# A change to a kernel

A Trainium2 kernel in Tile. Each change is traced through the code before it is run; then its result is given, and at the end why.

## The inputs

From the reference program:

~~~python
D_MODEL = 1024
BATCH = 1
SEQ = 1024
DEPTH = 1
PLE_DIM = 256
N_BRANCH = 4
BRANCH_W = D_MODEL // N_BRANCH
N_IN_BLOCKS = 10
CONV_A_WIDTH = 3
ATT_HEADS = 4
ATT_HEAD_DIM = BRANCH_W // ATT_HEADS
DSW_GROUPS = ((128, 1), (512, 4), (2048, 16))
SGU_CHUNK = 128
SGU_GROUPS = 4
CONF_KERNEL = 31
FFN_HIDDEN = -(-8 * D_MODEL // (3 * 256)) * 256
EPS = 1e-6
kernel_name = 'hybrid_parallel_gated_mixers'
_first_inputs = setup_inputs
_narrow_inputs = setup_inputs
~~~

The reference program's inputs, by name, type and shape:

~~~text
x: float32 [1, 1024, 1024]
p: float32 [1, 1, 1024, 256]
g_mix: float32 [1, 1024]
w_in: float32 [1, 1024, 2560]
conv_a: float32 [1, 3, 256]
sgu_ln_g: float32 [1, 256]
sgu_ln_b: float32 [1, 256]
sgu_w: float32 [1, 4, 128, 128]
sgu_b: float32 [1, 4, 128]
conf_dw: float32 [1, 31, 256]
conf_ln_g: float32 [1, 256]
conf_ln_b: float32 [1, 256]
w_branch: float32 [1, 4, 256, 1024]
w_merge_gate: float32 [1, 4, 1024, 1024]
w_out: float32 [1, 1024, 1024]
g_ffn: float32 [1, 1024]
w_ffn_in: float32 [1, 1024, 5632]
w_ffn_out: float32 [1, 2816, 1024]
g_ple: float32 [1, 1024]
w_ple_gate: float32 [1, 1024, 1024]
w_ple_proj: float32 [1, 256, 1024]
g_final: float32 [1024]
~~~

## The kernel

This version passes the check below.

~~~python
import math
from contextlib import ExitStack
import concourse.bass as bass
import concourse.tile as tile
from concourse import mybir
from concourse._compat import with_exitstack
F32 = mybir.dt.float32
F32R = mybir.dt.float32r
AF = mybir.ActivationFunctionType
ALU = mybir.AluOpType
P = 128
S = 1024
D = 1024
KD = D // P
NB = S // P
HID = 2816
NJ = HID // P
CA = 3
CK = 31
EPS = 1e-6
NEG = 3.0e38
CHUNKS = (2, 4, 4, 4, 4, 4)
ORDER = (0, 1, 2, 3)
PIECES = ((0, 768), (768, 256))
V_GMIX, V_GFFN, V_GPLE, V_GFIN = 0, 8, 16, 24
V_CA = 32
V_CK = V_CA + 2 * CA
V_LNG = V_CK + 2 * CK
V_LNB = V_LNG + 2
V_END = V_LNB + 2
@with_exitstack
def mixers_kernel(ctx, tc, xT, pT, vec, mask, sgu_ln, sgu_wT, sgu_b, w_in, w_tok, w_gate, w_br, w_out,
                  w_fi, w_fo, w_pg, w_pp, outT):
    nc = tc.nc
    const = ctx.enter_context(tc.tile_pool(name="const", bufs=1))
    xp = ctx.enter_context(tc.tile_pool(name="xp", bufs=16))
    wp = ctx.enter_context(tc.tile_pool(name="wp", bufs=2))
    gp = ctx.enter_context(tc.tile_pool(name="gp", bufs=1))
    sm = ctx.enter_context(tc.tile_pool(name="sm", bufs=4))
    psg = ctx.enter_context(tc.tile_pool(name="psg", bufs=2, space=bass.MemoryType.PSUM))
    psa = ctx.enter_context(tc.tile_pool(name="psa", bufs=2, space=bass.MemoryType.PSUM))
    SLOTS = {"T": 4, "sg": 2, "at": 5, "vt": 2, "mk": 1, "sc": 1, "Y0": 4, "YA": 4, "YC": 4, "Y2": 4, "rs": 1}
    BIG = ("at",) * 5 + ("vt",) * 2 + ("sc",)
    def T(name, dt=F32, w=S, tag="T"):
        return gp.tile([P, w], dt, tag=tag, name=name, padded_shape=[P, S], bufs=SLOTS[tag])
    def M(name, k):
        return T(name, tag=BIG[k])
    turn = {"n": 0, "cycle": ("g", "g", "s")}
    def G(name):
        tag = turn["cycle"][turn["n"] % len(turn["cycle"])]
        turn["n"] += 1
        return psg.tile([P, S], F32, tag=tag, name=name, bufs=2 if tag == "g" else 1)
    def A(name):
        return psa.tile([P, 512], F32, tag="a", name=name)
    vs = const.tile([P, V_END], F32, name="vs")
    nc.scalar.dma_start(vs, vec)
    epst = const.tile([P, 1], F32, name="epst")
    nc.vector.memset(epst, EPS)
    onesf = const.tile([P, P], F32, name="onesf")
    nc.vector.memset(onesf, 1.0)
    onesr = const.tile([P, P], F32R, name="onesr")
    nc.scalar.copy(onesr, onesf)
    ident = const.tile([P, P], F32, name="ident")
    nc.gpsimd.affine_select(ident, onesf, pattern=[[-1, P]], compare_op=ALU.is_equal, fill=0.0,
                            base=0, channel_multiplier=1)
    def load_w(name, ap, n=S):
        out = []
        piece = min(n, 512)
        for c in range(0, n, piece):
            raw = wp.tile([P, piece], F32, tag=f"wr{piece}", name=f"{name}r{c}", bufs=2 if piece == 256 else 3)
            nc.sync.dma_start(raw, ap[:, c:c + piece] if len(ap.shape) == 2 else ap)
            hi = wp.tile([P, piece], F32R, tag=f"wh{piece}", name=f"{name}h{c}", bufs=2 if piece == 256 else 3)
            lo = wp.tile([P, piece], F32R, tag=f"wl{piece}", name=f"{name}l{c}", bufs=2 if piece == 256 else 3)
            nc.scalar.copy(hi, raw)
            nc.vector.tensor_sub(lo, raw, hi.bitcast(F32))
            out += [(hi[:, j:j + P], lo[:, j:j + P]) for j in range(0, piece, P)]
        return out
    def mm_k(ps, w, act, first, last, cols=(0, 512), width=S):
        wh, wl = w
        ah, al = act
        for i, (ww, aa) in enumerate(((wh, ah), (wh, al), (wl, ah))):
            for c in cols:
                e = min(c + 512, width)
                nc.tensor.matmul(ps[:, c:e], ww, aa[:, c:e], start=(first and i == 0), stop=(last and i == 2))
    def gemm(ps, w, acts):
        n = len(acts)
        for k in range(n):
            mm_k(ps, w[k], acts[k], k == 0, k == n - 1)
    class Norm:
        def __init__(self, name, gcol, alloc):
            self.name, self.gcol, self.parts, self.acc, self.alloc = name, gcol, [], None, alloc
        def add(self, k, x, cuts=((0, S),)):
            g = vs[:, self.gcol + k:self.gcol + k + 1]
            hi, lo = self.alloc(f"{self.name}h{k}", k), self.alloc(f"{self.name}l{k}", k)
            for c, w in cuts:
                nc.scalar.activation(hi[:, c:c + w], x[:, c:c + w], AF.Copy, scale=g)
                nc.vector.scalar_tensor_tensor(lo[:, c:c + w], x[:, c:c + w], g, hi[:, c:c + w].bitcast(F32),
                                               ALU.mult, ALU.subtract)
            self.parts.append((hi, lo))
            sq = T(f"{self.name}sq{k}")
            nc.scalar.activation(sq, x, AF.Square)
            if k == 0:
                self.acc = sq
            else:
                nc.vector.tensor_add(self.acc, self.acc, sq)
        def rstd(self):
            return rsqrt_sum(self.name, self.acc, 1.0 / D, tag="rs")[0]
    def rsqrt_col(name, accs, scale, nb):
        ps = A(name + "ss")
        for b in range(nb):
            for i, t in enumerate(accs):
                nc.tensor.matmul(ps[:, b:b + 1], t[:, b * P:(b + 1) * P], onesf[:, 0:1], start=(i == 0),
                                 stop=(i == len(accs) - 1))
        sr = sm.tile([P, nb], F32, tag="sr", name=name + "sr", bufs=2, padded_shape=[P, NB])
        nc.scalar.activation(sr, ps[:, :nb], AF.Sqrt, bias=epst, scale=scale)
        nc.vector.reciprocal(sr, sr)
        return sr
    def rsqrt_sum(name, acc, scale, w=S, tag="T"):
        nb = w // P
        sr = rsqrt_col(name, [acc], scale, nb)
        parts = sm.tile([P, 2, nb], F32R, tag="srp", name=name + "srp", bufs=2, padded_shape=[P, 2, NB])
        nc.vector.tensor_copy(parts[:, 0, :], sr)
        nc.vector.tensor_sub(parts[:, 1, :], sr, parts[:, 0, :].bitcast(F32))
        dg = [T(f"{name}dg{i}", F32R, w) for i in range(2)]
        for i in range(2):
            nc.vector.tensor_mul(dg[i].rearrange("p (b c) -> p b c", c=P),
                                 ident.unsqueeze(1).to_broadcast([P, nb, P]),
                                 parts[:, i, :].bitcast(F32).unsqueeze(2).to_broadcast([P, nb, P]))
        r = T(name + "r", F32, w, tag)
        for c in range(0, w, 512):
            n = min(512, w - c)
            ps = A(name + f"ps{c}")
            for i in range(2):
                nc.tensor.matmul(ps[:, :n], onesr, dg[i][:, c:c + n], start=(i == 0), stop=(i == 1))
            nc.scalar.copy(r[:, c:c + n], ps[:, :n])
        return r, sr
    def X(name, k=0):
        return xp.tile([P, S], F32R, tag="x", name=name)
    def Y(name, k):
        return T(name, F32R, S, ("Y0", "YA", "YC", "Y2")[k // 2])
    first = (18, 16, 6)
    ps1 = {i: G(f"pj{i}") for i in first}
    w1 = {}
    for n, i in enumerate(first):
        w1[i] = [T(f"w1{hl}{i}", F32R, S, "Y0" if n < 2 else "YA") for hl in "hl"]
    n1 = Norm("n1", V_GMIX, X)
    def w_first(k, i):
        raw = wp.tile([P, 512], F32, tag="wr512", name=f"w1r{i}{k}", bufs=3)
        nc.sync.dma_start(raw, w_in[i, :, k * P:k * P + 512])
        hi, lo = (t[:, k * P:k * P + 512] for t in w1[i])
        nc.scalar.copy(hi, raw)
        nc.vector.tensor_sub(lo, raw, hi.bitcast(F32))
    def mm_first(k):
        for i in first:
            mm_k(ps1[i], [t[:, k * P:(k + 1) * P] for t in w1[i]], n1.parts[k], k == 0, k == KD - 1)
    for k in range(KD):
        xt = M(f"x{k}", k)
        cuts = ((0, 512), (512, 512)) if k == 0 else ((0, S),)
        for n, (c, w) in enumerate(cuts):
            nc.sync.dma_start(xt[:, c:c + w], xT[k * P:(k + 1) * P, c:c + w])
            if k == 0 and n == 0:
                w_first(k, first[0])
        if k % 4 == 0:
            for i in first[1 if k == 0 else 0:]:
                w_first(k, i)
        n1.add(k, xt, cuts)
        if k < KD - 3:
            mm_first(k)
    acts = n1.parts
    rs, rtok = rsqrt_sum("n1", n1.acc, 1.0 / D, tag="rs")
    rt = sm.tile([P, NB], F32, tag="rt", name="rt", bufs=1)
    nc.vector.tensor_copy(rt, rtok)
    for k in range(KD - 3, KD):
        mm_first(k)
    maskt = T("maskt", tag="mk")
    nc.sync.dma_start(maskt, mask)
    def proj_tile(i):
        if i in ps1:
            return ps1[i]
        w = load_w(f"wi{i}", w_in[i])
        ps = G(f"pj{i}")
        gemm(ps, w, acts)
        return ps
    def proj_tok(name, w_t, outs):
        for half in range(2):
            ps = [G(f"{name}{half}{j}") for j in range(2)]
            for c in range(4):
                raw = wp.tile([P, 512], F32, tag="wr512", name=f"{name}r{half}{c}", bufs=3)
                nc.sync.dma_start(raw, w_t[:, c * 512:(c + 1) * 512])
                hi = wp.tile([P, 512], F32R, tag="wh512", name=f"{name}h{half}{c}", bufs=3)
                lo = wp.tile([P, 512], F32R, tag="wl512", name=f"{name}l{half}{c}", bufs=3)
                nc.scalar.copy(hi, raw)
                nc.vector.tensor_sub(lo, raw, hi.bitcast(F32))
                for j in range(4):
                    for kk in range(2):
                        k = 2 * c + kk
                        wh, wl = hi[:, kk * 256:(kk + 1) * 256], lo[:, kk * 256:(kk + 1) * 256]
                        o = ps[j // 2][:, (j % 2) * 512:(j % 2) * 512 + 256]
                        b = half * 4 + j
                        ah, al = (t[:, b * P:(b + 1) * P] for t in acts[k])
                        nc.tensor.matmul(o, ah, wh, start=(k == 0), stop=False)
                        nc.tensor.matmul(o, ah, wl, start=False, stop=False)
                        nc.tensor.matmul(o, al, wh, start=False, stop=(k == KD - 1))
            for j in range(4):
                b = half * 4 + j
                nc.vector.tensor_scalar(outs[b], ps[j // 2][:, (j % 2) * 512:(j % 2) * 512 + 256], rt[:, b:b + 1],
                                        None, ALU.mult)
    def conv_tap(acc, y, col, taps, j):
        wj = vs[:, col + j:col + j + 1]
        d = taps - 1 - j
        if d == 0:
            nc.vector.tensor_scalar(acc, y, wj, None, ALU.mult)
        else:
            nc.vector.scalar_tensor_tensor(acc[:, d:], y[:, :S - d], wj, acc[:, d:], ALU.mult, ALU.add)
    cv, cy = [], []
    def conf_gate(ct):
        ps = proj_tile(18 + ct)
        sg = T(f"cg{ct}")
        nc.vector.tensor_mul(sg, ps, rs)
        nc.scalar.activation(sg, sg, AF.Sigmoid)
        ps = proj_tile(16 + ct)
        y = T(f"cy{ct}", tag="YC")
        nc.vector.tensor_mul(y, ps, rs)
        nc.vector.tensor_mul(y, y, sg)
        cy.append(y)
        acc = T(f"cacc{ct}", tag="YC")
        conv_tap(acc, y, V_CK + ct * CK, CK, CK - 1)
        cv.append(acc)
    vtok = [T(f"vt{i}", tag="vt") for i in range(2)]
    def qk(ct):
        qs, kd = [], []
        kl = None
        for nm, i in (("q", 6 + ct), ("k", 8 + ct)):
            ps = proj_tile(i)
            t = T(f"{nm}{ct}")
            if nm == "q":
                nc.vector.scalar_tensor_tensor(t, ps, -(64.0 ** -0.5), rs, ALU.mult, ALU.mult)
                for h in range(2):
                    a, b = slice(h * 64, h * 64 + 64), slice(64 - h * 64, 128 - h * 64)
                    d = T(f"qs{ct}{h}", F32R, S, "at")
                    nc.scalar.copy(d[a, :], t[a, :])
                    nc.vector.tensor_sub(d[b, :], t[a, :], d[a, :].bitcast(F32))
                    qs.append(d)
            else:
                nc.vector.tensor_mul(t, ps, rs)
                kl = T(f"kl{ct}", F32R, S, "at")
                for h in range(2):
                    a, b = slice(h * 64, h * 64 + 64), slice(64 - h * 64, 128 - h * 64)
                    d = T(f"kd{ct}{h}", F32R, S, "at")
                    nc.scalar.copy(d[a, :], t[a, :])
                    nc.scalar.copy(d[b, :], t[a, :])
                    nc.vector.tensor_sub(kl[a, :], t[a, :], d[a, :].bitcast(F32))
                    kd.append(d)
        return qs, kd, kl
    yb = [[T(f"yb{ct}{hl}", F32R, S, "Y0") for hl in "hl"] for ct in range(2)]
    prs = [T(f"pr{i}", tag="Y2") for i in range(2)]
    pts = [T(f"pt{i}", tag="Y2") for i in range(2)]
    def attend(ct, qs, kd, kl):
        for b in range(NB):
            L = (b + 1) * P
            rl = sm.tile([P, 2, 64], F32, tag="rl", name=f"rl{ct}{b}", bufs=2)
            for h in range(2):
                a = slice(h * 64, h * 64 + 64)
                sc = psg.tile([P, S], F32, tag="s", name=f"sc{ct}{b}{h}", bufs=1)
                q = qs[h][:, b * P:(b + 1) * P]
                for c in range(0, L, 512):
                    n = min(512, L - c)
                    nc.tensor.matmul(sc[:, c:c + n], q, kd[h][:, c:c + n], start=True, stop=False)
                    nc.tensor.matmul(sc[:, c:c + n], q[a, :], kl[a, c:c + n], start=False, stop=True)
                pr, pt = prs[h], pts[h]
                nm = sm.tile([P, 1], F32, tag="nm", name=f"nm{ct}{b}{h}")
                ls = sm.tile([P, 1], F32, tag="ls", name=f"ls{ct}{b}{h}")
                nc.vector.tensor_tensor_reduce(out=pr[:, :L], in0=sc[:, :L], in1=maskt[:, S - L:], scale=1.0,
                                               scalar=NEG, op0=ALU.add, op1=ALU.min, accum_out=nm)
                nc.scalar.activation(pr[:, :L], pr[:, :L], AF.Exp, bias=nm, scale=-1.0, accum_out=ls)
                nc.vector.reciprocal(ls, ls)
                nc.vector.tensor_copy(rl[:, h, :], ls.to_broadcast([P, 64]))
                for c in range(0, L, 512):
                    n = min(512, L - c)
                    pa = A(f"ptp{ct}{b}{h}{c}")
                    for j in range(n // P):
                        nc.tensor.transpose(pa[:, j * P:(j + 1) * P], pr[:, c + j * P:c + (j + 1) * P], ident)
                    nc.scalar.copy(pt[:, c:c + n], pa[:, :n])
            po = A(f"po{ct}{b}")
            for j in range(b + 1):
                for h in range(2):
                    hc = (j % 4) * 256 + ct * P + h * 64
                    nc.tensor.matmul(po[h * 64:h * 64 + 64, :P], vtok[j // 4][:, hc:hc + 64],
                                     pts[h][:, j * P:(j + 1) * P], start=(j == 0), stop=(j == b))
            pa = A(f"rT{ct}{b}")
            nc.tensor.transpose(pa[:, :P], rl.rearrange("p h c -> p (h c)"), ident)
            rb = sm.tile([P, P], F32, tag="rb", name=f"rb{ct}{b}", bufs=2)
            nc.scalar.copy(rb, pa[:, :P])
            nc.vector.tensor_mul(rb, rb, po[:, :P])
            hi, lo = (t[:, b * P:(b + 1) * P] for t in yb[ct])
            nc.scalar.copy(hi, rb)
            nc.vector.tensor_sub(lo, rb, hi.bitcast(F32))
    conf_gate(0)
    at0 = qk(0)
    proj_tok("vp", w_tok[0], [vtok[b // 4][:, (b % 4) * 256:(b % 4 + 1) * 256] for b in range(NB)])
    conf_gate(1)
    turn["cycle"] = ("g",)
    attend(0, *at0)
    attend(1, *qk(1))
    def parts(name, t, tag):
        if tag == "X":
            hi, lo = X(name + "h"), X(name + "l")
        else:
            hi, lo = T(name + "h", F32R, S, tag), T(name + "l", F32R, S, tag)
        nc.scalar.copy(hi, t)
        nc.vector.tensor_sub(lo, t, hi.bitcast(F32))
        return hi, lo
    ya = []
    for ct in range(2):
        ps = proj_tile(2 + ct)
        ac = T(f"ac{ct}")
        nc.vector.tensor_mul(ac, ps, rs)
        ps = proj_tile(4 + ct)
        ax = T(f"ax{ct}")
        nc.vector.tensor_mul(ax, ps, rs)
        nc.vector.tensor_mul(ax, ax, ac)
        for j in reversed(range(CA)):
            conv_tap(ac, ax, V_CA + ct * CA, CA, j)
        ps = proj_tile(ct)
        nc.vector.tensor_mul(ax, ps, rs)
        nc.vector.tensor_mul(ax, ax, ac)
        ya.append(parts(f"ya{ct}", ax, "YA"))
    lnb = sm.tile([P, 2, 256], F32, tag="lnb", name="lnb", bufs=1)
    nc.sync.dma_start(lnb, sgu_ln.partition_broadcast(P))
    sgc = T("sgc", F32, 6 * P, "sc").rearrange("p (g c) -> p g c", c=P)
    bsg, wst = sgc[:, 0:2, :], sgc[:, 2:6, :]
    for g in range(4):
        nc.sync.dma_start(bsg[(g % 2) * 64:(g % 2) * 64 + 64, g // 2, :], sgu_b[g].partition_broadcast(64))
    nc.sync.dma_start(wst, sgu_wT)
    nc.gpsimd.affine_select(wst, wst, pattern=[[0, 4], [1, P]], compare_op=ALU.is_ge, fill=0.0, base=0,
                            channel_multiplier=-1)
    svt = [T(f"svt{i}", tag="sg") for i in range(2)]
    proj_tok("sp", w_tok[1], [svt[b // 4][:, (b % 4) * 256:(b % 4 + 1) * 256] for b in range(NB)])
    st = sm.tile([P, NB, 6], F32, tag="st", name="st", bufs=1)
    mv = sm.tile([P, NB, 2], F32, tag="mv", name="mv", bufs=1)
    for b in range(NB):
        v = svt[b // 4][:, (b % 4) * 256:(b % 4 + 1) * 256]
        nc.vector.bn_stats(st[:, b, :], v)
        nc.vector.bn_aggr(mv[:, b, :], st[:, b, :])
    sr = sm.tile([P, NB], F32, tag="svr", name="svr", bufs=1)
    nc.scalar.activation(sr, mv[:, :, 1], AF.Sqrt, bias=epst, scale=1.0)
    nc.vector.reciprocal(sr, sr)
    for b in range(NB):
        v = svt[b // 4][:, (b % 4) * 256:(b % 4 + 1) * 256]
        nc.vector.tensor_scalar(v, v, mv[:, b, 0:1], sr[:, b:b + 1], ALU.subtract, ALU.mult)
    for t in svt:
        tv = t.rearrange("p (b c) -> p b c", c=256)
        nc.vector.tensor_mul(tv, tv, lnb[:, 0:1, :].to_broadcast([P, 4, 256]))
        nc.vector.tensor_add(tv, tv, lnb[:, 1:2, :].to_broadcast([P, 4, 256]))
    yc = []
    for ct in range(2):
        ps = proj_tile(12 + ct)
        u = T(f"su{ct}")
        nc.vector.tensor_mul(u, ps, rs)
        t = T(f"sy{ct}")
        for half in range(2):
            mx = A(f"mx{ct}{half}")
            for j in range(4):
                for g2 in range(2):
                    g = 2 * ct + g2
                    nc.tensor.matmul(mx[g2 * 64:g2 * 64 + 64, j * P:(j + 1) * P],
                                     svt[half][:, j * 256 + g * 64:j * 256 + (g + 1) * 64],
                                     wst[:, g, :], start=True, stop=True)
            nc.vector.tensor_add(t[:, half * 512:(half + 1) * 512].rearrange("p (b c) -> p b c", c=P),
                                 mx.rearrange("p (b c) -> p b c", c=P),
                                 bsg[:, ct:ct + 1, :].to_broadcast([P, 4, P]))
        nc.vector.tensor_mul(t, t, u)
        yc.append(parts(f"yc{ct}", t, "Y2"))
    taps = [(ct, j) for j in reversed(range(CK - 1)) for ct in range(2)]
    def conf_norm():
        csum = T("csum")
        nc.vector.tensor_add(csum, cv[0], cv[1])
        for c in (0, 512):
            mu = A(f"cmu{c}")
            nc.tensor.matmul(mu, onesf, csum[:, c:c + 512], start=True, stop=True)
            for ct in range(2):
                y = cv[ct][:, c:c + 512]
                nc.vector.scalar_tensor_tensor(y, mu, -1.0 / 256, y, ALU.mult, ALU.add)
        sq0, sq1 = T("csq0"), T("csq1")
        nc.scalar.activation(sq0, cv[0], AF.Square)
        nc.scalar.activation(sq1, cv[1], AF.Square)
        nc.vector.tensor_add(sq0, sq0, sq1)
        cr = rsqrt_sum("cln", sq0, 1.0 / 256)[0]
        for ct in range(2):
            nc.vector.tensor_mul(cv[ct], cv[ct], cr)
            t = T(f"cs{ct}")
            nc.scalar.activation(t, cv[ct], AF.Silu, bias=vs[:, V_LNB + ct:V_LNB + ct + 1],
                                 scale=vs[:, V_LNG + ct:V_LNG + ct + 1])
            yd.append(parts(f"yd{ct}", t, "YC"))
    yd = []
    ys = (ya, yb, yc, yd)
    turn["cycle"] = ("g", "g", "s")
    mgs = []
    for br in ORDER:
        for m in range(KD):
            w = load_w(f"wg{m}{br}", w_gate[br, m])
            ps = G(f"gt{m}{br}")
            gemm(ps, w, acts)
            sg = T(f"sg{m}{br}", tag="sg")
            nc.vector.tensor_mul(sg, ps, rs)
            nc.scalar.activation(sg, sg, AF.Sigmoid)
            pb = G(f"br{m}{br}")
            gemm(pb, load_w(f"wb{m}{br}", w_br[m, :, br * 256:(br + 1) * 256], 256), ys[br])
            if br == ORDER[0]:
                mgs.append(M(f"mg{m}", m))
                done = nc.vector.tensor_mul(mgs[m], sg, pb)
            else:
                nc.vector.tensor_mul(sg, sg, pb)
                done = nc.vector.tensor_add(mgs[m], mgs[m], sg)
            with tc.issue_after(done.ins):
                for ct, j in taps[:4]:
                    conv_tap(cv[ct], cy[ct], V_CK + ct * CK, CK, j)
                taps = taps[4:]
        if br == ORDER[1]:
            conf_norm()
    mgs = [parts(f"m{m}", mg, "X") for m, mg in enumerate(mgs)]
    n2 = Norm("n2", V_GFFN, Y)
    x1 = []
    def finish_x(ps, m, norm, res, new=False):
        t = M(f"{norm.name}x{m}", m) if new else res
        nc.vector.tensor_add(t, ps, res)
        norm.add(m, t)
        return t
    for m in range(KD):
        xr = T(f"xr{m}", tag="sg")
        nc.sync.dma_start(xr, xT[m * P:(m + 1) * P, :])
        ps = G(f"wo{m}")
        gemm(ps, load_w(f"wo{m}", w_out[m]), mgs)
        x1.append(finish_x(ps, m, n2, xr, True))
    r2 = n2.rstd()
    n3 = Norm("n3", V_GPLE, Y)
    x2 = []
    j = 0
    for ci, cn in enumerate(CHUNKS):
        fs = []
        k0 = j
        for _ in range(cn):
            pg = G(f"fg{j}")
            gemm(pg, load_w(f"wfg{j}", w_fi[j]), n2.parts)
            t = T(f"ft{j}", tag="sg")
            nc.vector.tensor_mul(t, pg, r2)
            nc.scalar.activation(t, t, AF.Silu)
            pu = G(f"fu{j}")
            gemm(pu, load_w(f"wfu{j}", w_fi[NJ + j]), n2.parts)
            nc.vector.tensor_mul(t, t, pu)
            nc.vector.tensor_mul(t, t, r2)
            fs.append(parts(f"f{j}", t, "X"))
            j += 1
        last = ci == len(CHUNKS) - 1
        per = 4 // cn
        for m0 in range(0, KD, per):
            w = load_w(f"wfo{ci}_{m0}", w_fo[:, m0:m0 + per, k0:k0 + cn, :], 512)
            for mm in range(per):
                m = m0 + mm
                ps = G(f"fo{ci}_{m}")
                gemm(ps, w[mm * cn:(mm + 1) * cn], fs)
                if last:
                    x2.append(finish_x(ps, m, n3, x1[m]))
                else:
                    nc.vector.tensor_add(x1[m], x1[m], ps)
    r3 = n3.rstd()
    def xparts(name, ap):
        t = T(name + "r", tag="sg")
        nc.sync.dma_start(t, ap)
        return parts(name, t, "X")
    pp = [xparts(f"pp{k}", pT[k * P:(k + 1) * P, :]) for k in range(2)]
    wpp = []
    for i in range(2):
        hi, lo = xparts(f"wpp{i}", w_pp[:, i * S:(i + 1) * S])
        wpp += [(hi[:, c:c + P], lo[:, c:c + P]) for c in range(0, S, P)]
    kept = {}
    late = []
    def finish(ci, c0, H, acc):
        def norm():
            late.append(rsqrt_sum(f"fin{ci}", acc, 1.0 / D, H)[0])
        def out(m):
            xs = x2[m][:, c0:c0 + H]
            nc.vector.scalar_tensor_tensor(xs, xs, vs[:, V_GFIN + m:V_GFIN + m + 1], late[-1], ALU.mult, ALU.mult)
            (nc.sync if m % 2 else nc.scalar).dma_start(outT[m * P:(m + 1) * P, c0:c0 + H], xs)
        return [norm] + [lambda m=m: out(m) for m in range(KD)]
    ORD2 = (4, 5, 6, 7, 0, 1, 2, 3)
    xg = []
    steps = []
    for ci, (c0, H) in enumerate(PIECES):
        acc = T(f"oacc{ci}", F32, H, "sg")
        for m in (tuple(range(KD)), ORD2)[ci]:
            if m in kept:
                w = kept[m]
            elif m >= 4:
                hi, lo = X(f"wpgh{m}"), X(f"wpgl{m}")
                for c in (0, 512):
                    raw = wp.tile([P, 512], F32, tag="wr512", name=f"wpgr{m}{c}", bufs=3)
                    nc.sync.dma_start(raw, w_pg[m, :, c:c + 512])
                    nc.scalar.copy(hi[:, c:c + 512], raw)
                    nc.vector.tensor_sub(lo[:, c:c + 512], raw, hi[:, c:c + 512].bitcast(F32))
                w = kept[m] = [(hi[:, c:c + P], lo[:, c:c + P]) for c in range(0, S, P)]
            else:
                w = load_w(f"wpg{ci}{m}", w_pg[m])
            if H > 512:
                pg, po = G(f"pg{ci}{m}"), G(f"pq{ci}{m}")
            else:
                pg = G(f"pg{ci}{m}")
                po = pg[:, 512:]
            for ps, ww, aa in ((pg, w, n3.parts), (po, wpp[2 * m:2 * m + 2], pp)):
                n = len(aa)
                for k in range(n):
                    mm_k(ps, ww[k], [t[:, c0:c0 + H] for t in aa[k]], k == 0, k == n - 1, cols=range(0, H, 512),
                         width=H)
            t = T(f"pt{ci}{m}", F32, H)
            nc.vector.tensor_mul(t, pg[:, :H], r3[:, c0:c0 + H])
            if ci == 1 and m == ORD2[-1]:
                gate, t = t, T(f"pu{ci}{m}", F32, H)
                nc.scalar.activation(gate, gate, AF.Sigmoid)
                ahead = sm.tile([P, 1], F32, tag="nm", name="ahead")
                nc.scalar.activation(ahead, gate[:, 0:1], AF.Sqrt)
            else:
                gate = t
                nc.scalar.activation(gate, gate, AF.Sigmoid)
            nc.vector.tensor_mul(t, gate, po[:, :H])
            xs = x2[m][:, c0:c0 + H]
            nc.vector.tensor_add(xs, xs, t)
            if m == 4 * ci:
                nc.scalar.activation(acc, xs, AF.Square)
            elif ci == 0 or m != ORD2[-1]:
                nc.scalar.activation(t, xs, AF.Square)
                nc.vector.tensor_add(acc, acc, t)
            if ci == 1:
                n = ORD2.index(m)
                if n % 4 == 0:
                    xg.append(T(f"xg{n}", tag=("mk", "sg")[n // 4]))
                if m == ORD2[-1]:
                    nc.scalar.activation(t, xs, AF.Square)
                nc.scalar.activation(xg[-1][:, (n % 4) * H:(n % 4 + 1) * H], xs, AF.Copy,
                                     scale=vs[:, V_GFIN + m:V_GFIN + m + 1])
            for step in steps[:2]:
                step()
            steps = steps[2:]
        if ci == 0:
            steps = finish(ci, c0, H, acc)
    nb = H // P
    sr = rsqrt_col("fin1", [acc, t], 1.0 / D, nb)
    dg = T("fin1dg", F32, H)
    nc.vector.tensor_mul(dg.rearrange("p (b c) -> p b c", c=P), ident.unsqueeze(1).to_broadcast([P, nb, P]),
                         sr.unsqueeze(2).to_broadcast([P, nb, P]))
    rp = A("fin1r")
    for b in range(nb):
        nc.tensor.matmul(rp[:, b * P:(b + 1) * P], onesf, dg[:, b * P:(b + 1) * P], start=True, stop=True)
    for n in range(0, KD, 2):
        xs = xg[n // 4][:, (n % 4) * H:(n % 4 + 2) * H].rearrange("p (m t) -> p m t", t=H)
        nc.vector.tensor_mul(xs, xs, rp[:, :H].unsqueeze(1).to_broadcast([P, 2, H]))
        m = ORD2[n]
        (nc.sync if n % 4 else nc.scalar).dma_start(
            outT[m * P:(m + 2) * P, c0:c0 + H].rearrange("(m p) t -> p m t", p=P), xs)
def _mask():
    import numpy as np
    i = np.arange(P)[:, None]
    col = np.arange(S)[None, :]
    d = i + P * (NB - 1 - col // P) - col % P
    n = ((d >= 0) & (d <= 128)).astype(np.int64)
    n += (d >= 0) & (d <= 512) & (d % 4 == 0)
    n += (d >= 0) & (d <= 2048) & (d % 16 == 0)
    out = np.full((P, S), NEG, np.float32)
    for c in (1, 2, 3):
        out[n == c] = -math.log(c)
    return out
def _layout(i):
    import numpy as np
    def tiles(w):
        k, m = w.shape
        return np.ascontiguousarray(w.reshape(k // P, P, m // P, P).transpose(2, 1, 0, 3)).reshape(m // P, P, k)
    def cols(v):
        return v.reshape(-1, P).T
    def taps(w):
        return np.concatenate([w[:, c * P:(c + 1) * P].T for c in range(2)], 1)
    a = {k: np.asarray(v) for k, v in i.items()}
    out = {}
    out["xT"] = a["x"][0].T
    out["pT"] = a["p"][0, 0].T
    out["vec"] = np.concatenate([cols(a["g_mix"][0]), cols(a["g_ffn"][0]), cols(a["g_ple"][0]), cols(a["g_final"]),
                                 taps(a["conv_a"][0]), taps(a["conf_dw"][0]),
                                 cols(a["conf_ln_g"][0]), cols(a["conf_ln_b"][0])], 1)
    out["mask"] = _mask()
    out["sgu_ln"] = np.stack([a["sgu_ln_g"][0], a["sgu_ln_b"][0]])
    out["sgu_wT"] = a["sgu_w"][0].transpose(2, 0, 1)
    out["sgu_b"] = a["sgu_b"][0]
    out["w_in"] = tiles(a["w_in"][0])
    out["w_tok"] = np.stack([np.ascontiguousarray(
        a["w_in"][0][:, c:c + 256].reshape(KD, P, 256).transpose(1, 0, 2)).reshape(P, KD * 256)
        for c in (10 * P, 14 * P)])
    out["w_gate"] = np.stack([tiles(w) for w in a["w_merge_gate"][0]])
    wb = a["w_branch"][0].reshape(4, 2, P, KD, P)
    out["w_br"] = wb.transpose(3, 2, 0, 1, 4).reshape(KD, P, S)
    out["w_out"] = tiles(a["w_out"][0])
    out["w_fi"] = tiles(a["w_ffn_in"][0])
    out["w_fo"] = a["w_ffn_out"][0].reshape(NJ, P, KD, P).transpose(1, 2, 0, 3)
    out["w_pg"] = tiles(a["w_ple_gate"][0])
    out["w_pp"] = a["w_ple_proj"][0].reshape(2, P, KD, P).transpose(1, 2, 0, 3).reshape(P, 2 * S)
    return {k: np.ascontiguousarray(v) for k, v in out.items()}
def kernel(**inputs):
    import numpy as np
    import concourse.bacc as bacc
    from concourse.bass_utils import run_bass_kernel_spmd as run
    nc = bacc.Bacc("TRN2", target_bir_lowering=False, num_devices=1, dynamic_dma_scratch_size=1024)
    arrays, args = {}, []
    for name, a in _layout(inputs).items():
        arrays[f"in_{name}"] = a
        args.append(nc.dram_tensor(f"in_{name}", a.shape, mybir.dt.from_np(a.dtype), kind="ExternalInput").ap())
    args.append(nc.dram_tensor("out_0", (D, S), F32, kind="ExternalOutput").ap())
    with tile.TileContext(nc) as tc:
        mixers_kernel(tc, *args)
    r = run(nc, [arrays], core_ids=[0])
    return np.ascontiguousarray(r.results[0]["out_0"].T)[None]
~~~

## The check

Each version is built for the chip and then run in the instruction-level simulator with its race detector on. The run must end, and the outputs must be finite and agree with the reference within bounds. A version can fail by a data race, a semaphore race, a deadlock, NaN or inf, wrong values, a read of memory that it has not written, or a refusal by the build. The simulator fills memory that was never written with NaN and refuses most reads of bytes that still belong to an earlier tile. Tile gives a tile its slot at its first write; tiles of one tag take their slots in the order in which the code first writes them, while other ready work may be reordered; a deadlock over slots is found when the kernel is built. The race detector takes semaphore waits and drains, with what follows from them, as order. Queue order serves between TensorE's matmuls and transposes, except in the row-tile case below; on another engine it does not order a compute instruction's write after an earlier compute instruction's read, whatever the distance. It also counts as data races, when nothing orders them, two engines on one PSUM bank and 32-partition quadrant, reads included; two matmuls from different row tiles of one tiling mode into one bank and quadrant; and two Pool instructions in which different Q7 cores both read or both write the same 16 partitions, the cores being counted from each operand's start partition. A wait on an engine's compute instruction covers its earlier compute instructions. Most reads of SBUF or PSUM bytes last written under another tensor's name are refused, padding included.

## Change 1, to the kernel above

~~~diff
--- before.py
+++ after.py
@@ -104,7 +104,7 @@
             else:
                 nc.vector.tensor_add(self.acc, self.acc, sq)
         def rstd(self):
-            return rsqrt_sum(self.name, self.acc, 1.0 / D, tag="rs")[0]
+            return rsqrt_all(self.name, self.acc, 1.0 / D, tag="rs")
     def rsqrt_col(name, accs, scale, nb):
         ps = A(name + "ss")
         for b in range(nb):
@@ -118,14 +118,14 @@
     def rsqrt_sum(name, acc, scale, w=S, tag="T"):
         nb = w // P
         sr = rsqrt_col(name, [acc], scale, nb)
-        parts = sm.tile([P, 2, nb], F32R, tag="srp", name=name + "srp", bufs=2, padded_shape=[P, 2, NB])
-        nc.vector.tensor_copy(parts[:, 0, :], sr)
-        nc.vector.tensor_sub(parts[:, 1, :], sr, parts[:, 0, :].bitcast(F32))
+        srp = sm.tile([P, 2, nb], F32R, tag="srp", name=name + "srp", bufs=2, padded_shape=[P, 2, NB])
+        nc.vector.tensor_copy(srp[:, 0, :], sr)
+        nc.vector.tensor_sub(srp[:, 1, :], sr, srp[:, 0, :].bitcast(F32))
         dg = [T(f"{name}dg{i}", F32R, w) for i in range(2)]
         for i in range(2):
             nc.vector.tensor_mul(dg[i].rearrange("p (b c) -> p b c", c=P),
                                  ident.unsqueeze(1).to_broadcast([P, nb, P]),
-                                 parts[:, i, :].bitcast(F32).unsqueeze(2).to_broadcast([P, nb, P]))
+                                 srp[:, i, :].bitcast(F32).unsqueeze(2).to_broadcast([P, nb, P]))
         r = T(name + "r", F32, w, tag)
         for c in range(0, w, 512):
             n = min(512, w - c)
@@ -134,6 +134,16 @@
                 nc.tensor.matmul(ps[:, :n], onesr, dg[i][:, c:c + n], start=(i == 0), stop=(i == 1))
             nc.scalar.copy(r[:, c:c + n], ps[:, :n])
         return r, sr
+    def rsqrt_all(name, acc, scale, tag="T"):
+        hl = parts(name + "s", acc, "T")
+        r = T(name + "r", tag=tag)
+        for c in (0, 512):
+            ps = A(name + f"ps{c}")
+            for i in range(2):
+                nc.tensor.matmul(ps, onesr, hl[i][:, c:c + 512], start=(i == 0), stop=(i == 1))
+            nc.scalar.activation(r[:, c:c + 512], ps, AF.Sqrt, bias=epst, scale=scale)
+        nc.vector.reciprocal(r, r)
+        return r
     def X(name, k=0):
         return xp.tile([P, S], F32R, tag="x", name=name)
     def Y(name, k):
@@ -205,6 +215,103 @@
                 b = half * 4 + j
                 nc.vector.tensor_scalar(outs[b], ps[j // 2][:, (j % 2) * 512:(j % 2) * 512 + 256], rt[:, b:b + 1],
                                         None, ALU.mult)
+    def conv_tap(acc, y, col, taps, j):
+        wj = vs[:, col + j:col + j + 1]
+        d = taps - 1 - j
+        if d == 0:
+            nc.vector.tensor_scalar(acc, y, wj, None, ALU.mult)
+        else:
+            nc.vector.scalar_tensor_tensor(acc[:, d:], y[:, :S - d], wj, acc[:, d:], ALU.mult, ALU.add)
+    cv, cy = [], []
+    def conf_gate(ct):
+        ps = proj_tile(18 + ct)
+        sg = T(f"cg{ct}")
+        nc.vector.tensor_mul(sg, ps, rs)
+        nc.scalar.activation(sg, sg, AF.Sigmoid)
+        ps = proj_tile(16 + ct)
+        y = T(f"cy{ct}", tag="YC")
+        nc.vector.tensor_mul(y, ps, rs)
+        nc.vector.tensor_mul(y, y, sg)
+        cy.append(y)
+        acc = T(f"cacc{ct}", tag="YC")
+        conv_tap(acc, y, V_CK + ct * CK, CK, CK - 1)
+        cv.append(acc)
+    vtok = [T(f"vt{i}", tag="vt") for i in range(2)]
+    def qk(ct):
+        qs, kd = [], []
+        kl = None
+        for nm, i in (("q", 6 + ct), ("k", 8 + ct)):
+            ps = proj_tile(i)
+            t = T(f"{nm}{ct}")
+            if nm == "q":
+                nc.vector.scalar_tensor_tensor(t, ps, -(64.0 ** -0.5), rs, ALU.mult, ALU.mult)
+                for h in range(2):
+                    a, b = slice(h * 64, h * 64 + 64), slice(64 - h * 64, 128 - h * 64)
+                    d = T(f"qs{ct}{h}", F32R, S, "at")
+                    nc.scalar.copy(d[a, :], t[a, :])
+                    nc.vector.tensor_sub(d[b, :], t[a, :], d[a, :].bitcast(F32))
+                    qs.append(d)
+            else:
+                nc.vector.tensor_mul(t, ps, rs)
+                kl = T(f"kl{ct}", F32R, S, "at")
+                for h in range(2):
+                    a, b = slice(h * 64, h * 64 + 64), slice(64 - h * 64, 128 - h * 64)
+                    d = T(f"kd{ct}{h}", F32R, S, "at")
+                    nc.scalar.copy(d[a, :], t[a, :])
+                    nc.scalar.copy(d[b, :], t[a, :])
+                    nc.vector.tensor_sub(kl[a, :], t[a, :], d[a, :].bitcast(F32))
+                    kd.append(d)
+        return qs, kd, kl
+    yb = [[T(f"yb{ct}{hl}", F32R, S, "Y0") for hl in "hl"] for ct in range(2)]
+    prs = [T(f"pr{i}", tag="Y2") for i in range(2)]
+    pts = [T(f"pt{i}", tag="Y2") for i in range(2)]
+    def attend(ct, qs, kd, kl):
+        for b in range(NB):
+            L = (b + 1) * P
+            rl = sm.tile([P, 2, 64], F32, tag="rl", name=f"rl{ct}{b}", bufs=2)
+            for h in range(2):
+                a = slice(h * 64, h * 64 + 64)
+                sc = psg.tile([P, S], F32, tag="s", name=f"sc{ct}{b}{h}", bufs=1)
+                q = qs[h][:, b * P:(b + 1) * P]
+                for c in range(0, L, 512):
+                    n = min(512, L - c)
+                    nc.tensor.matmul(sc[:, c:c + n], q, kd[h][:, c:c + n], start=True, stop=False)
+                    nc.tensor.matmul(sc[:, c:c + n], q[a, :], kl[a, c:c + n], start=False, stop=True)
+                pr, pt = prs[h], pts[h]
+                nm = sm.tile([P, 1], F32, tag="nm", name=f"nm{ct}{b}{h}")
+                ls = sm.tile([P, 1], F32, tag="ls", name=f"ls{ct}{b}{h}")
+                nc.vector.tensor_tensor_reduce(out=pr[:, :L], in0=sc[:, :L], in1=maskt[:, S - L:], scale=1.0,
+                                               scalar=NEG, op0=ALU.add, op1=ALU.min, accum_out=nm)
+                nc.scalar.activation(pr[:, :L], pr[:, :L], AF.Exp, bias=nm, scale=-1.0, accum_out=ls)
+                nc.vector.reciprocal(ls, ls)
+                nc.vector.tensor_copy(rl[:, h, :], ls.to_broadcast([P, 64]))
+                for c in range(0, L, 512):
+                    n = min(512, L - c)
+                    pa = A(f"ptp{ct}{b}{h}{c}")
+                    for j in range(n // P):
+                        nc.tensor.transpose(pa[:, j * P:(j + 1) * P], pr[:, c + j * P:c + (j + 1) * P], ident)
+                    nc.scalar.copy(pt[:, c:c + n], pa[:, :n])
+            po = A(f"po{ct}{b}")
+            for j in range(b + 1):
+                for h in range(2):
+                    hc = (j % 4) * 256 + ct * P + h * 64
+                    nc.tensor.matmul(po[h * 64:h * 64 + 64, :P], vtok[j // 4][:, hc:hc + 64],
+                                     pts[h][:, j * P:(j + 1) * P], start=(j == 0), stop=(j == b))
+            pa = A(f"rT{ct}{b}")
+            nc.tensor.transpose(pa[:, :P], rl.rearrange("p h c -> p (h c)"), ident)
+            rb = sm.tile([P, P], F32, tag="rb", name=f"rb{ct}{b}", bufs=2)
+            nc.scalar.copy(rb, pa[:, :P])
+            nc.vector.tensor_mul(rb, rb, po[:, :P])
+            hi, lo = (t[:, b * P:(b + 1) * P] for t in yb[ct])
+            nc.scalar.copy(hi, rb)
+            nc.vector.tensor_sub(lo, rb, hi.bitcast(F32))
+    conf_gate(0)
+    at0 = qk(0)
+    proj_tok("vp", w_tok[0], [vtok[b // 4][:, (b % 4) * 256:(b % 4 + 1) * 256] for b in range(NB)])
+    conf_gate(1)
+    turn["cycle"] = ("g",)
+    attend(0, *at0)
+    attend(1, *qk(1))
     def conv_tap(acc, y, col, taps, j):
         wj = vs[:, col + j:col + j + 1]
         d = taps - 1 - j
@@ -385,7 +492,7 @@
         nc.scalar.activation(sq0, cv[0], AF.Square)
         nc.scalar.activation(sq1, cv[1], AF.Square)
         nc.vector.tensor_add(sq0, sq0, sq1)
-        cr = rsqrt_sum("cln", sq0, 1.0 / 256)[0]
+        cr = rsqrt_all("cln", sq0, 1.0 / 256)
         for ct in range(2):
             nc.vector.tensor_mul(cv[ct], cv[ct], cr)
             t = T(f"cs{ct}")
@@ -504,8 +611,7 @@
             if H > 512:
                 pg, po = G(f"pg{ci}{m}"), G(f"pq{ci}{m}")
             else:
-                pg = G(f"pg{ci}{m}")
-                po = pg[:, 512:]
+                pg, po = G(f"pg{ci}{m}"), A(f"pq{ci}{m}")
             for ps, ww, aa in ((pg, w, n3.parts), (po, wpp[2 * m:2 * m + 2], pp)):
                 n = len(aa)
                 for k in range(n):
@@ -513,15 +619,8 @@
                          width=H)
             t = T(f"pt{ci}{m}", F32, H)
             nc.vector.tensor_mul(t, pg[:, :H], r3[:, c0:c0 + H])
-            if ci == 1 and m == ORD2[-1]:
-                gate, t = t, T(f"pu{ci}{m}", F32, H)
-                nc.scalar.activation(gate, gate, AF.Sigmoid)
-                ahead = sm.tile([P, 1], F32, tag="nm", name="ahead")
-                nc.scalar.activation(ahead, gate[:, 0:1], AF.Sqrt)
-            else:
-                gate = t
-                nc.scalar.activation(gate, gate, AF.Sigmoid)
-            nc.vector.tensor_mul(t, gate, po[:, :H])
+            nc.scalar.activation(t, t, AF.Sigmoid)
+            nc.vector.tensor_mul(t, t, po[:, :H])
             xs = x2[m][:, c0:c0 + H]
             nc.vector.tensor_add(xs, xs, t)
             if m == 4 * ci:
@@ -537,9 +636,9 @@
                     nc.scalar.activation(t, xs, AF.Square)
                 nc.scalar.activation(xg[-1][:, (n % 4) * H:(n % 4 + 1) * H], xs, AF.Copy,
                                      scale=vs[:, V_GFIN + m:V_GFIN + m + 1])
-            for step in steps[:2]:
+            for step in steps[:2 if m in ORD2[:2] else 1]:
                 step()
-            steps = steps[2:]
+            steps = steps[2 if m in ORD2[:2] else 1:]
         if ci == 0:
             steps = finish(ci, c0, H, acc)
     nb = H // P
~~~

### Trace

1. The hunks in order.
 - `rstd` calls a new `rsqrt_all`.
 - In `rsqrt_sum`, the local `parts` becomes `srp`, with the same tag and shape.
 - `rsqrt_all` is new: two "T" tiles through `parts`, one result tile, two `A` tiles (tag "a"), Sqrt on ScalarE, reciprocal on VectorE.
 - A block of about 97 lines, from `def conv_tap` to `attend(1, *qk(1))`, is added after `proj_tok`. The original block still follows it as context. It touches PSUM tags "g", "s", "a" and, among others, SBUF tags "T", "YC", "vt", "at", "Y0", "Y2".
 - `conf_norm` uses `rsqrt_all`.
 - In the last phase, `po` of the 256-wide piece moves to `A`, the `gate`/`ahead` branch goes, and the step slices change.

2. Rename. Does `srp` still reach every reader? The copy, the subtraction and the `to_broadcast` all name `srp`. The outer `parts` is defined after the attention code, and `rsqrt_all` is first called from `conf_norm`, later still, so the closure resolves. This closes.

3. `rsqrt_all`, values. `parts(name + "s", acc, "T")` gives hi and lo in F32R. `onesr` times hi plus `onesr` times lo sums each column over 128 partitions and gives every partition the sum. Each `ps` is [128, 512] F32, one bank, with `start=(i == 0)` on hi and `stop` on lo. `AF.Sqrt` with `bias=epst, scale=scale` reads PSUM and writes SBUF, which ScalarE may do; the reciprocal then covers both written halves. The formula is the same rsqrt of a mean plus EPS.

4. `rsqrt_all`, slots. "T" has 4. In `conf_norm`, `csq1` is finished after the add; `csq0`, the hi part, the lo part and `clnr` make four at most. `rstd` writes its result to tag "rs", bufs 1. For `n2` that tile follows `n1r`, whose last reader is the gate loop, earlier in the code. No cycle is seen here.

5. The last phase. `A(f"pq{ci}{m}")` is a one-bank tile with 512 columns, and the 256-wide piece uses 256. PSUM stays at 2x2 banks for "g", 2 for "s", 2 for "a": 8. `t` is written by `tensor_mul`, passed through Sigmoid in place and multiplied by `po`; every input is in SBUF except the one PSUM operand, which VectorE may have. `finish` gives 1 + 8 = 9 steps. In piece 1 the order is 4, 5, 6, 7, 0, 1, 2, 3: two steps at m=4, two at m=5, then one at each of six, so 10 places for 9 steps. `norm` runs first, so `late[-1]` exists. On the final trip `AF.Square` writes `t` before `rsqrt_col` reads `[acc, t]`. Nothing fails here.

6. The added block. Is it only definitions? No: it ends in `conf_gate(0)`, `at0 = qk(0)`, `proj_tok("vp", ...)`, `conf_gate(1)`, `attend(0, *at0)`, `attend(1, *qk(1))`, and the context below repeats all of these. The work is therefore traced twice. As plain arithmetic the second pass would give the same values, since `cv, cy = [], []` and the fresh `vtok`, `yb`, `prs`, `pts` replace the first set. The matter is what outlives the first pass.

7. Which tiles are read by both passes? `proj_tile` begins `if i in ps1: return ps1[i]`, and `ps1` is never emptied. So `conf_gate(0)` reads `ps1[18]` and `ps1[16]`, and `qk(0)` reads `ps1[6]`, in pass one and again in pass two. These are PSUM tiles made by `ps1 = {i: G(f"pj{i}") for i in first}` with the cycle ("g", "g", "s"):
 - turn 0: `pj18`, tag "g";
 - turn 1: `pj16`, tag "g";
 - turn 2: `pj6`, tag "s".
 Tag "g" has bufs 2 and "s" has 1, so all three slots are taken by the first matmuls of `mm_first(0)`. A tile's release depends on all its accessors, so none of the three is free until pass two has read it.

8. Pass one by hand. `conf_gate(0)`: `cg0` (tag "T") is written from `pj18`; `cy0` and `cacc0` take "YC" slots. `qk(0)`: `proj_tile(6)` returns `pj6`, and `q0` (tag "T") is written. Then `proj_tile(8)`: 8 is not in `ps1`, so `ps = G("pj8")` at turn 3, and 3 % 3 = 0 gives "g". Its first write is the first matmul of `gemm`. Both "g" slots hold `pj18` and `pj16`, still owed reads by pass two.

9. Could those later reads be moved ahead, since other ready work may be reordered? The pass-two read of `pj18` is `nc.vector.tensor_mul(sg, ps, rs)`, the first write of the second `cg0`, tag "T". First writes of a tag keep code order. Before it in tag "T" stand pass one's `cg0`, `q0`, `k0`, then `cg1`, `q1`, `k1`. The first write of `k0` is `nc.vector.tensor_mul(t, ps, rs)` with `ps` the `pj8` tile. So:
 - `pj8` waits for a "g" slot;
 - releasing `pj18` waits for the second `cg0`;
 - the second `cg0` waits, in tag order, for `k0`;
 - `k0` waits for `pj8`.
 That is a ring.

10. Could `pj16` be freed instead? Its pass-two read is `nc.vector.tensor_mul(y, ps, rs)`, the first write of the second `cy0` in "YC". Before it in that tag stand pass one's `cy1` and `cacc1`. `cy1` reads `pj17`, from `proj_tile(17)`, a `G` tile whose turn comes after `pj8`, `vp00`, `vp01`, `vp10`, `vp11`, `pj19`. Turn 4 is `vp00`, tag "g", after `pj8` in that tag; turn 10 % 3 for `pj17` depends on the count, checked here: `pj8` 3, `vp00` 4, `vp01` 5, `vp10` 6, `vp11` 7, `pj19` 8, `pj17` 9, so `pj17` is "g" and also stands behind `pj8`. The second exit is shut too. (`pj19` at turn 8 is "s", held by `pj6`, which is held the same way.)

11. Could the build break the ring by releasing `pj18` at its last pass-one read? That would lose data that pass two still reads, and the release rule counts all accessors. Whether the builder objects to a repeated tile name, such as `cg0` made twice, is not in the printed lines, so no verdict rests on it. In the unchanged kernel each `ps1` entry was read by only one pass, so `pj8` found a "g" slot after `conf_gate(0)`.

12. Weighing. The norm rewrite, the PSUM move and the step schedule hold up. The repeated block keeps both "g" slots held by `pj18` and `pj16` until reads that stand, in tag order, behind work needing a "g" slot. This does not depend on timing, and it is met while the build assigns slots, before any simulated value. The forecast is a deadlock over slots.

Verdict before the run: it deadlocks (chance of passing: 3 in 100).

### Result

The version deadlocked.

~~~text
DeadlockException: Deadlock detected!
Tile vpr10_595 (needed by I-596, InstDMACopy from kernel.py::199) is waiting for a slot of tag 'wr512' of pool 'wp' (bufs=3); all of that tag's slots are held by vpr01_499, vpr02_529, vpr03_559.
Tile vph01_501 (needed by I-503, InstTensorCopy from kernel.py::202) is waiting for a slot of tag 'wh512' of pool 'wp' (bufs=3); all of that tag's slots are held by vph00_471, wi8h0_397, wi8h512_403.
Tile wb40r0_4596 (needed by I-4597, InstDMACopy from kernel.py::71) is waiting for a slot of tag 'wr256' of pool 'wp' (bufs=2); all of that tag's slots are held by wb20r0_4418, wb30r0_4507.
Tile wb20h0_4420 (needed by I-4422, InstTensorCopy from kernel.py::74) is waiting for a slot of tag 'wh256' of pool 'wp' (bufs=2); all of that tag's slots are held by wb00h0_4242, wb10h0_4331.
Tile pj8_407 (needed by I-408, InstMatmult from kernel.py::84) is waiting for a slot of tag 'g' of pool 'psg' (bufs=2); all of that tag's slots are held by pj16_87, pj18_86.
Tile vp01_468 (needed by I-487, InstMatmult from kernel.py::211) is waiting for a slot of tag 's' of pool 'psg' (bufs=1); all of that tag's slots are held by pj6_88.
If the tiles on a line above must be live at the same time, raise bufs= for their tag or give some of them another tag.
  line 713, in kernel: with tile.TileContext(nc) as tc:
~~~

## Trying a fix

Steps 6 to 10 found it: pj8_407, needed by I-408, waits for a 'g' slot held by pj16_87 and pj18_86; vp01_468 likewise waits for 's' behind pj6_88. The added copy before the original block must go, so each is read by one pass.

~~~diff
--- before.py
+++ after.py
@@ -216,101 +216,4 @@
                 nc.vector.tensor_scalar(outs[b], ps[j // 2][:, (j % 2) * 512:(j % 2) * 512 + 256], rt[:, b:b + 1],
                                         None, ALU.mult)
-    def conv_tap(acc, y, col, taps, j):
-        wj = vs[:, col + j:col + j + 1]
-        d = taps - 1 - j
-        if d == 0:
-            nc.vector.tensor_scalar(acc, y, wj, None, ALU.mult)
-        else:
-            nc.vector.scalar_tensor_tensor(acc[:, d:], y[:, :S - d], wj, acc[:, d:], ALU.mult, ALU.add)
-    cv, cy = [], []
-    def conf_gate(ct):
-        ps = proj_tile(18 + ct)
-        sg = T(f"cg{ct}")
-        nc.vector.tensor_mul(sg, ps, rs)
-        nc.scalar.activation(sg, sg, AF.Sigmoid)
-        ps = proj_tile(16 + ct)
-        y = T(f"cy{ct}", tag="YC")
-        nc.vector.tensor_mul(y, ps, rs)
-        nc.vector.tensor_mul(y, y, sg)
-        cy.append(y)
-        acc = T(f"cacc{ct}", tag="YC")
-        conv_tap(acc, y, V_CK + ct * CK, CK, CK - 1)
-        cv.append(acc)
-    vtok = [T(f"vt{i}", tag="vt") for i in range(2)]
-    def qk(ct):
-        qs, kd = [], []
-        kl = None
-        for nm, i in (("q", 6 + ct), ("k", 8 + ct)):
-            ps = proj_tile(i)
-            t = T(f"{nm}{ct}")
-            if nm == "q":
-                nc.vector.scalar_tensor_tensor(t, ps, -(64.0 ** -0.5), rs, ALU.mult, ALU.mult)
-                for h in range(2):
-                    a, b = slice(h * 64, h * 64 + 64), slice(64 - h * 64, 128 - h * 64)
-                    d = T(f"qs{ct}{h}", F32R, S, "at")
-                    nc.scalar.copy(d[a, :], t[a, :])
-                    nc.vector.tensor_sub(d[b, :], t[a, :], d[a, :].bitcast(F32))
-                    qs.append(d)
-            else:
-                nc.vector.tensor_mul(t, ps, rs)
-                kl = T(f"kl{ct}", F32R, S, "at")
-                for h in range(2):
-                    a, b = slice(h * 64, h * 64 + 64), slice(64 - h * 64, 128 - h * 64)
-                    d = T(f"kd{ct}{h}", F32R, S, "at")
-                    nc.scalar.copy(d[a, :], t[a, :])
-                    nc.scalar.copy(d[b, :], t[a, :])
-                    nc.vector.tensor_sub(kl[a, :], t[a, :], d[a, :].bitcast(F32))
-                    kd.append(d)
-        return qs, kd, kl
-    yb = [[T(f"yb{ct}{hl}", F32R, S, "Y0") for hl in "hl"] for ct in range(2)]
-    prs = [T(f"pr{i}", tag="Y2") for i in range(2)]
-    pts = [T(f"pt{i}", tag="Y2") for i in range(2)]
-    def attend(ct, qs, kd, kl):
-        for b in range(NB):
-            L = (b + 1) * P
-            rl = sm.tile([P, 2, 64], F32, tag="rl", name=f"rl{ct}{b}", bufs=2)
-            for h in range(2):
-                a = slice(h * 64, h * 64 + 64)
-                sc = psg.tile([P, S], F32, tag="s", name=f"sc{ct}{b}{h}", bufs=1)
-                q = qs[h][:, b * P:(b + 1) * P]
-                for c in range(0, L, 512):
-                    n = min(512, L - c)
-                    nc.tensor.matmul(sc[:, c:c + n], q, kd[h][:, c:c + n], start=True, stop=False)
-                    nc.tensor.matmul(sc[:, c:c + n], q[a, :], kl[a, c:c + n], start=False, stop=True)
-                pr, pt = prs[h], pts[h]
-                nm = sm.tile([P, 1], F32, tag="nm", name=f"nm{ct}{b}{h}")
-                ls = sm.tile([P, 1], F32, tag="ls", name=f"ls{ct}{b}{h}")
-                nc.vector.tensor_tensor_reduce(out=pr[:, :L], in0=sc[:, :L], in1=maskt[:, S - L:], scale=1.0,
-                                               scalar=NEG, op0=ALU.add, op1=ALU.min, accum_out=nm)
-                nc.scalar.activation(pr[:, :L], pr[:, :L], AF.Exp, bias=nm, scale=-1.0, accum_out=ls)
-                nc.vector.reciprocal(ls, ls)
-                nc.vector.tensor_copy(rl[:, h, :], ls.to_broadcast([P, 64]))
-                for c in range(0, L, 512):
-                    n = min(512, L - c)
-                    pa = A(f"ptp{ct}{b}{h}{c}")
-                    for j in range(n // P):
-                        nc.tensor.transpose(pa[:, j * P:(j + 1) * P], pr[:, c + j * P:c + (j + 1) * P], ident)
-                    nc.scalar.copy(pt[:, c:c + n], pa[:, :n])
-            po = A(f"po{ct}{b}")
-            for j in range(b + 1):
-                for h in range(2):
-                    hc = (j % 4) * 256 + ct * P + h * 64
-                    nc.tensor.matmul(po[h * 64:h * 64 + 64, :P], vtok[j // 4][:, hc:hc + 64],
-                                     pts[h][:, j * P:(j + 1) * P], start=(j == 0), stop=(j == b))
-            pa = A(f"rT{ct}{b}")
-            nc.tensor.transpose(pa[:, :P], rl.rearrange("p h c -> p (h c)"), ident)
-            rb = sm.tile([P, P], F32, tag="rb", name=f"rb{ct}{b}", bufs=2)
-            nc.scalar.copy(rb, pa[:, :P])
-            nc.vector.tensor_mul(rb, rb, po[:, :P])
-            hi, lo = (t[:, b * P:(b + 1) * P] for t in yb[ct])
-            nc.scalar.copy(hi, rb)
-            nc.vector.tensor_sub(lo, rb, hi.bitcast(F32))
-    conf_gate(0)
-    at0 = qk(0)
-    proj_tok("vp", w_tok[0], [vtok[b // 4][:, (b % 4) * 256:(b % 4 + 1) * 256] for b in range(NB)])
-    conf_gate(1)
-    turn["cycle"] = ("g",)
-    attend(0, *at0)
-    attend(1, *qk(1))
     def conv_tap(acc, y, col, taps, j):
         wj = vs[:, col + j:col + j + 1]
~~~

With one copy left, pj18, pj16 and pj6 are each read once, before or at the work that needs their slots, as in the passing kernel. No tile is added. What the deadlock may have hidden is the rest of the change: `rsqrt_all` needs four "T" tiles at most, PSUM stays at 8 banks, and 10 step places serve 9 steps. These counts close, so only a small risk remains. Chance of passing: 93 in 100.

The patched version passed the check.

The run confirms that the patched version builds without the deadlock and passes, the rest of the change included; it was not run on a chip. The patch cures the fault. It gives up only the repeated block, which added no new values. "The added copy before the original block must go" is too strict: what closes the ring here is that both passes read the `ps1` tiles, and removing either copy takes one pass's reads away.

## Why change 1 failed

The rule that decides comes from the language and the check: a tile's release depends on all its accessors, and tiles of one tag are first written in code order. So a slot cannot be freed at the first pass's last read. In the passing kernel these calls stood once: each `ps1` tile had its only read before the work that needed its slot.

On a chip. The build stops while the instructions are being ordered, so no program exists and nothing reaches a chip.

The trace in hindsight. Steps 7 to 10 decided it, and their mechanism holds: shared `ps1` tiles, two "g" slots, the "T" order that puts `k0` before the second `cg0`, and the "YC" order that puts `cy1` before the second `cy0`. The "turn 10" that step 10 names in passing for `pj17` is turn 9, as its own list says.

Step 11 left open whether repeated tile names are refused; the build went on to this deadlock without such a refusal. The other hunks, closed in steps 2 to 5, remain in the patched version, which passed.

To carry over. When a hunk adds definitions, check whether it also repeats the calls beneath them; for each tile cached across calls, such as those in `ps1`, find its last reader and ask whether a later tile of the same tag must come before that reader.
